# Two-layer conditioned transformer with convolution, attention and gated feed-forward

A Trainium2 kernel in Tile, and a series of changes to it. Each change is traced through the code, then its result is given.

The kernel keeps the residual stream `self.x` in eight SBUF tiles of 128 partitions by `T` = 776 columns: 512 latent tokens, a gap of eight, and 256 context tokens. Float32 operands of the large products are split into a high and a low half, and `mm3` adds three TensorE matmuls per 128-row step into a PSUM slot. In `start`, `mod_piece` accumulates modulation sums in four partition quadrants, transposes them and adds a bias, `rstd` broadcasts the inverse norm over the partitions, and `mod_in` builds the operands of the first products. Layer 0 then applies gated convolutions and a feed-forward, and layer 1 applies attention and a feed-forward on the latent tokens. Tracked reads and writes give the waits between engines, and `issue_after` adds queue order on one engine.

## The inputs

The reference program's inputs, by name, type and shape:

~~~text
x: float32 [1, 512, 1024]
c: float32 [1, 1024]
ctx: float32 [1, 256, 1024]
c_ctx: float32 [1024]
w_mod: float32 [2, 1024, 6144]
b_mod: float32 [2, 6144]
norm_mix: float32 [2, 1024]
norm_ffn: float32 [2, 1024]
w_in_ab: float32 [1, 1024, 2560]
conv_a: float32 [1, 3, 512]
conv_b: float32 [1, 31, 512]
conv_b_bias: float32 [1, 512]
ln_b_gain: float32 [1, 512]
ln_b_bias: float32 [1, 512]
w_out_ab: float32 [1, 1024, 1024]
w_qkv: float32 [1, 1024, 1536]
w_o: float32 [1, 1024, 1024]
sinks: float32 [1, 16]
w_up: float32 [2, 1024, 5632]
w_conv_ffn: float32 [2, 3, 5632]
w_down: float32 [2, 2816, 1024]
final_norm: float32 [1024]
~~~

## The kernel

This version passes the check below. Parts that the changes do not touch are left out, as marked.

~~~python
from collections import deque
from contextlib import ExitStack, contextmanager, nullcontext
from functools import partial
import numpy as np
import concourse.bacc as bacc
import concourse.bass as bass
import concourse.tile as tile
from concourse import mybir
from concourse.bass_utils import run_bass_kernel_spmd
F32 = mybir.dt.float32
BF16 = mybir.dt.bfloat16
F32R = mybir.dt.float32r
I32 = mybir.dt.int32
AF = mybir.ActivationFunctionType
ALU = mybir.AluOpType
PSUM = bass.MemoryType.PSUM
P = 128
DM = 1024
KT = DM // P
SEQ = 512
CTX = 256
GRID_W = 64
C0 = SEQ + 8
T = C0 + CTX
TW = 896
FF = 2816
NF = FF // P
HD = 64
NH = 16
NKV = 4
NB = 4
EPS = 1e-6
NEG = -1e30
SCALE = HD ** -0.5
LAT = (0, SEQ)
CTXS = (C0, T)
HALVES = [(0, SEQ // 2), (SEQ // 2, SEQ)]
CB_TAPS = 31
CB_PAD = 15
CB_W = CB_PAD + SEQ + CB_PAD + CTX + CB_PAD
CB_N = SEQ + CB_PAD + CTX
FEW = 3
DOWNS = {
# ... lines 44 to 46 left out
GROUPS = [list(range(i, j)) for i, j in ((0, 4), (4, 8), (8, 12), (12, 17), (17, 22))]
PARAMS = {}
# ... lines 49 to 55 left out
NPAR = _n
class Kern:
    def __init__(self, tc, a, out):
        self.tc, self.nc, self.a, self.out = tc, tc.nc, a, out
    def run(self):
        with ExitStack() as ctx:
            self.pool = lambda name, bufs=1, **k: ctx.enter_context(self.tc.tile_pool(name=name, bufs=bufs, **k))
# ... lines 63 to 93 left out
    def gap(self, slot):
        self.nc.vector.memset(slot[:, SEQ:C0], 0.0)
    def psum(self, stack, name, tiles):
        pool = stack.enter_context(self.tc.tile_pool(name=name, bufs=1, space=PSUM, reuse_waits="tile"))
        return {t: [pool.tile([P, w], F32, name=f"{t}{i}") for i in range(n)] for t, (n, w) in tiles.items()}
    @contextmanager
    def phase(self, name, side="left"):
        with self.tc.tile_pool(name=name, bufs=1, side=side, reuse_waits="tile") as p:
            yield p
    def setup(self):
# ... lines 104 to 108 left out
        self.par = self.cst.tile([P, NPAR + 64], F32, name="par")[:, :NPAR]
        self.x = [self.cst.tile([P, T], F32, name=f"x{k}") for k in range(KT)]
# ... lines 111 to 113 left out
        self.ident = self.cst.tile([P, P], F32, name="ident")
        nc.sync.dma_start(self.ident, a["ident"])
        self.onesm = self.cst.tile([P, P], F32, name="onesm")
        nc.vector.memset(self.onesm, 1.0)
        self.ones2 = self.cst.tile([P, 2], F32, name="ones2")
        nc.vector.memset(self.ones2, 1.0 / DM)
        self.ones2b = self.cst.tile([P, 2], F32, name="ones2b")
        nc.vector.memset(self.ones2b, 2.0 / DM)
        self.mod = self.cst.tile([P, 2, 48, 2], F32, name="mod")
        self.gain = self.cst.tile([P, 4, KT, 2], F32, name="gain")
        self.csil = self.cst.tile([P, KT, 2], F32, name="csil")
        nc.scalar.activation(self.csil, self.p("cc").rearrange("p (k c) -> p k c", c=2), AF.Silu)
    def p(self, name):
        lo, hi = PARAMS[name]
        return self.par[:, lo:hi]
    def turn(self, slots):
        self.slots, self.slot_i = slots, 0
    def taken(self):
        s = self.slot()
        i = self.slot_i % len(self.slots)
        return s, (self.slots[i:] + self.slots[:i])[:-1]
    def slot(self):
        s = self.slots[self.slot_i % len(self.slots)]
        self.slot_i += 1
        return s
    def split(self, src, hi, lo):
        self.act_mark = self.nc.scalar.copy(hi, src)
        self.mark = self.nc.vector.tensor_tensor(lo, src, hi.bitcast(F32), op=ALU.subtract)
    def weights(self, dram, n=1024, into=None):
        raw = self.wts.tile([P, 1024], F32, name="wraw", tag="wraw", bufs=3)
        self.nc.sync.dma_start(raw[:, :n], dram)
        hi, lo = into or (self.wts.tile([P, 1024], F32R, name=t, tag=t, bufs=3) for t in ("whi", "wlo"))
        self.split(raw[:, :n], hi[:, :n], lo[:, :n])
        return hi, lo
    def spare(self, i, n=1024, tags=("whi", "wlo")):
        return [self.ph.tile([P, n], F32R, name=t, tag=f"{t}{i}") for t in tags]
    def mm3(self, out, w, k, xh, xl, first, last, more=False):
        hi, lo = (t[:, k * P:(k + 1) * P] for t in w)
        mm = partial(self.nc.tensor.matmul, skip_group_check=more)
        mm(out, lo, xh, start=first, stop=False)
        mm(out, hi, xl, start=False, stop=False)
        self.product = mm(out, hi, xh, start=False, stop=last)
    def gemm(self, out, w, rhs, lo, hi, ks=None, ends=None):
        first, last = ends or (0, len(rhs) - 1)
        for k in range(len(rhs)) if ks is None else ks:
            xh, xl = rhs[k]
            self.mm3(out, w, k, xh[:, lo:hi], xl[:, lo:hi], k == first, k == last)
    def wide_gemm(self, slot, w, rhs, segs, ks=None, ends=None):
        for lo, hi in segs:
            self.gemm(slot[:, lo:hi], w, rhs, lo, hi, ks, ends)
    def places(self, segs):
        wide = self.slots[0].shape[1] > SEQ
        s = [self.slot() for _ in segs[:1 if wide else None]]
        if len(s) < len(segs):
            return [s[0][:, lo:hi] for lo, hi in segs]
        return [t[:, lo % C0:][:, :hi - lo] for t, (lo, hi) in zip(s, segs)]
    def side_by_side(self, slots, rhs, segs, last=None):
        turns = [(seg, slice(None)) for seg in segs]
        if last:
            turns[-1:] = [(segs[-1], slice(last)), (segs[-1], slice(last, None))]
        for seg, some in turns:
            lo, hi = seg
            for k, x in enumerate(rhs):
                xh, xl = (t[:, lo:hi] for t in x)
                for s, w in zip(slots[some], self.pre[some]):
                    wh, wl = (t[:, k * P:(k + 1) * P] for t in w)
                    self.nc.tensor.matmul(s[:, lo:hi], wl, xh, start=k == 0, stop=False)
                    self.nc.tensor.matmul(s[:, lo:hi], wh, xh, start=False, stop=False)
                for s, w in zip(slots[some], self.pre[some]):
                    wh = w[0][:, k * P:(k + 1) * P]
                    self.nc.tensor.matmul(s[:, lo:hi], wh, xl, start=False, stop=k == len(rhs) - 1)
    def mod_piece(self, l, lo, hi, at, dram, acc, tr, room):
        nc = self.nc
        for quarter in range(4):
            if quarter == 2:
                yield
            w = room(quarter)
            nc.sync.dma_start(w, dram[quarter])
            for kk in range(2):
                k = quarter * 2 + kk
                for j in range(4):
                    nc.tensor.matmul(
                        acc[32 * j:32 * j + 2, :], self.csil[:, k, :], w[:, kk, j * P:(j + 1) * P],
                        start=k == 0, stop=k == KT - 1,
                    )
        sb = self.tmp.tile([P, P], F32, name="modsb", tag="r", bufs=1)
        nc.scalar.copy(sb, acc)
        nc.tensor.transpose(tr, sb, self.ident)
        sb = self.tmp.tile([P, P], F32, name="modsb", tag="r", bufs=1)
        nc.scalar.copy(sb, tr)
        nc.vector.tensor_tensor(
            self.mod[:, l, lo:hi, :].rearrange("p (a b) c -> p a b c", a=2)[:, :, at:at + 2, :],
            sb.rearrange("p (a b c) -> p a b c", a=2, b=2)[:, :, :, 0:2],
            self.p("bmod")[:, l * 48 + lo:l * 48 + hi].rearrange("p (a b) -> p a b", a=2)[:, :, at:at + 2]
            .unsqueeze(3).broadcast_to([P, 2, 2, 2]), op=ALU.add)
        yield
    def mod_rows(self, l, j0, n, conds):
        nc = self.nc
        def row(j):
            pool, tag = ((self.ph, "wmod"), (self.tmp, "ss"))[j % 2]
            w = pool.tile([P, DM], F32, name="wmod", tag=tag, bufs=1)
            with self.tc.issue_after(self.mark.ins):
                nc.sync.dma_start(w, self.a["wmt"][l, j])
                for c in range(conds):
                    junk = self.tmp.tile([P, DM], BF16, name="junk", tag="rd", bufs=1)
                    col = self.mod[:, l, j, c:c + 1]
                    nc.vector.tensor_tensor_reduce(junk, w, self.cb[:, c, :], 1.0, 0.0, ALU.mult, ALU.add, col)
        def bias():
            nc.vector.tensor_tensor(
                self.mod[:, l, j0:j0 + n, 0:conds], self.mod[:, l, j0:j0 + n, 0:conds],
                self.p("bmod")[:, l * 48 + j0:l * 48 + j0 + n].unsqueeze(2).broadcast_to([P, n, conds]), op=ALU.add)
        self.todo.extend(partial(row, j) for j in range(j0, j0 + n))
        self.todo.append(bias)
    def make_gain(self, n, l, chunk, norm, k0, k1, conds=2):
        g = self.gain[:, n, k0:k1, 0:conds]
        self.nc.vector.scalar_tensor_tensor(
            g, self.mod[:, l, chunk * 8 + k0:chunk * 8 + k1, 0:conds], 1.0,
            norm[:, k0:k1].unsqueeze(2).broadcast_to([P, k1 - k0, conds]), op0=ALU.add, op1=ALU.mult,
        )
    def new_ss(self):
        self.ss = self.tmp.tile([P, DM], F32, name="ss", tag="ss", bufs=1)
    def square_in(self, k, lo, hi, sq=None):
        nc = self.nc
        if k == 0:
            nc.scalar.activation(self.ss[:, lo:hi], self.x[0][:, lo:hi], AF.Square)
            return
        if sq is None:
            sq = self.tmp.tile([P, T], F32, name="sq", tag="tA")[:, :hi - lo]
        nc.scalar.activation(sq, self.x[k][:, lo:hi], AF.Square)
        nc.vector.tensor_tensor(self.ss[:, lo:hi], self.ss[:, lo:hi], sq, op=ALU.add)
    def inverse(self, ss, chunks, ones2, comp, eng):
        nc = self.nc
        n = len(chunks)
        for i, c in enumerate(chunks):
            self.stats = nc.tensor.matmul(comp[:, 2 * i:2 * i + 2], ss[:, c:c + P], ones2, start=True, stop=True)
        v, y, t = (self.tmp.tile([P, 6], F32, name=g, tag=g)[:, :n] for g in ("rv", "ry", "rt"))
        means = comp[:, :2 * n].rearrange("p (n c) -> p n c", c=2)[:, :, 0:1].squeeze(2)
        self.means = nc.scalar.activation(v, means, AF.Copy, bias=EPS)
        eng.tensor_scalar(y.bitcast(I32), v.bitcast(I32), -0.5, float(0x5F3759DF), op0=ALU.mult, op1=ALU.add)
        for _ in range(3):
            eng.tensor_tensor(t, y, y, op=ALU.mult)
            eng.tensor_tensor(t, t, v, op=ALU.mult)
            eng.tensor_scalar(t, t, -0.5, 1.5, op0=ALU.mult, op1=ALU.add)
            eng.tensor_tensor(y, t, y, op=ALU.mult)
        return y
    def rstd(self, ss, segs, ones2, slot, eng=None, pool=None, project=None):
        nc = self.nc
        chunks = [c for lo, hi in segs for c in range(lo, hi, P)]
        n = len(chunks)
        o = slot
        off = segs[0][0] - segs[0][0] % C0
        y = self.inverse(ss, chunks, ones2, o[:, segs[0][0] - off:segs[0][0] - off + 2 * n], eng or nc.gpsimd)
        d = (pool or self.tmp).tile([P, n, P], F32, name="rd", tag="rd", bufs=1)
        nc.vector.tensor_tensor(
            d, self.ident.unsqueeze(1).broadcast_to([P, n, P]), y.unsqueeze(2).broadcast_to([P, n, P]), op=ALU.mult
        )
        if project:
            with self.tc.issue_after(self.stats.ins):
                next(project)
        i = 0
        with self.tc.issue_after(self.product.ins) if project else nullcontext():
            for lo, hi in segs:
                m = (hi - lo) // P
                nc.tensor.matmul(
                    o[:, lo - off:hi - off], self.onesm, d[:, i:i + m, :].rearrange("p n c -> p (n c)"), start=True, stop=True)
                i += m
        return o[:, segs[0][0] - off:segs[-1][1] - off]
    def new_h(self, n=TW):
        return [tuple(self.act.tile([P, n], F32R, name="h", tag=f"h{c}{k}") for c in "hl") for k in range(KT)]
    def mod_in(self, h, k, r, n, l, shift, segs, raw=None):
        nc = self.nc
        lo, hi = segs[0][0], segs[-1][1]
        xr = self.tmp.tile([P, T], F32, name="xr", tag="tB")
        nc.vector.tensor_tensor(xr[:, lo:hi], self.x[k][:, lo:hi], r, op=ALU.mult)
        t = self.tmp.tile([P, T], F32, name="ht", tag="tC") if raw is None else raw(k, lo)
        for s0, s1 in segs:
            c = 0 if s0 < SEQ else 1
            if s0 == C0 and len(segs) > 1:
                s0 = SEQ
            gain, add = self.gain[:, n, k, c:c + 1], self.mod[:, l, shift * 8 + k, c:c + 1]
            if k < 2:
                nc.scalar.activation(h[k][0][:, s0:s1], xr[:, s0:s1], AF.Identity, scale=gain, bias=add)
                nc.vector.tensor_scalar(t[:, s0:s1], xr[:, s0:s1], gain, add, op0=ALU.mult, op1=ALU.add)
            else:
                nc.scalar.activation(t[:, s0:s1], xr[:, s0:s1], AF.Identity, scale=gain, bias=add)
        if k < 2:
            nc.vector.tensor_tensor(h[k][1][:, lo:hi], t[:, lo:hi], h[k][0][:, lo:hi].bitcast(F32), op=ALU.subtract)
        else:
            self.split(t[:, lo:hi], h[k][0][:, lo:hi], h[k][1][:, lo:hi])
    def modulated(self, h, r, n, l, shift, seg, raw=None):
        for k in range(KT):
            self.mod_in(h, k, r, n, l, shift, [seg], raw)
    def gate_in(self, k, acc, l, chunk, lo, hi):
        c = 0 if lo < SEQ else 1
        self.nc.vector.scalar_tensor_tensor(
            self.x[k][:, lo:hi], acc, self.mod[:, l, chunk * 8 + k, c:c + 1],
            self.x[k][:, lo:hi], op0=ALU.mult, op1=ALU.add,
        )
    def conv3(self, acc, u, w, n):
        nc = self.nc
        nc.scalar.activation(acc[:, :n], u[:, :n], AF.Copy, scale=w[:, 1:2])
        for o, i, j in ((slice(1, n), slice(0, n - 1), 0), (slice(0, n - 1), slice(1, n), 2)):
            nc.vector.scalar_tensor_tensor(acc[:, o], u[:, i], w[:, j:j + 1], acc[:, o], op0=ALU.mult, op1=ALU.add)
    def project(self, w, n, rhs, segs, l, chunk, ms=range(KT), lead=0, late=0, few=(), room={}):
        def close(m, acc, seg):
            self.gate_in(m, acc, l, chunk, *seg)
            self.square_in(m, *seg)
# ... lines 321 to 342 left out
        for i, (m, ww) in enumerate(held):
            if i in few:
                yield
            with self.tc.issue_after(last.ins):
                acc, = self.places(segs[1:])
                self.gemm(acc, ww, rhs, *segs[1])
                close(m, acc, segs[1])
        yield
    def start(self, ph):
        nc, a = self.nc, self.a
        segs = [LAT, CTXS]
        self.new_ss()
        for k in range(KT):
            self.square_in(k, 0, T)
        sl = [self.slot() for _ in range(3)]
        ms = self.slot()
        nc.vector.memset(ms[:, 0:P], 0.0)
        def piece(q):
            room = lambda _: ph.tile([P, 2, 512], F32, name="wmod", tag="wmod", bufs=14)
            for _ in self.mod_piece(0, 0, 16, 2 * q, a["wm0"][q], ms[:, 0:P], ms[:, 768:768 + P], room):
                pass
            self.make_gain(0, 0, 1, self.p("nmix")[:, 0:8], 2 * q, 2 * q + 2)
        piece(0)
        rp = self.rstd(self.ss, segs, self.ones2, sl[0], eng=nc.vector, pool=ph)
        r = self.tmp.tile([P, T], F32, name="r", tag="ss", bufs=1)
        nc.scalar.copy(r, rp)
        room = [[ph.tile([P, DM], F32R, name=t) for t in ("whi0", "wlo0")], None, None]
        first = [self.weights(a["w_in"][m], into=room[m]) for m in range(3)]
        piece(1)
        h = self.new_h()
        for q in range(4):
            for k in (2 * q, 2 * q + 1):
                self.mod_in(h, k, r, 0, 0, 0, segs)
            for k in (2 * q, 2 * q + 1):
                for s, w in zip(sl, first):
                    self.wide_gemm(s, w, h, segs, [k])
            if q == 0:
                piece(2)
                piece(3)
        return h, sl
    def layer0_input(self, h, sl):
        a = self.a
        segs = [LAT, CTXS]
        self.cacc, self.taps, self.last, y = [None] * 4, [], None, [None] * 8
        self.glu(0, sl[0], sl[1])
        self.ahead = self.weights(a["w_in"][3])
        sl.append(self.tile_in(3, h, segs))
        self.glu(1, sl[2], sl[3])
        for j in (2, 3):
            self.glu(j, *[self.tile_in(m, h, segs) for m in (2 * j, 2 * j + 1)])
        gates = self.gates()
        for j in range(4):
            y[j] = self.conva(j, h, segs, gates)
        self.tap(120)
        self.make_gain(1, 0, 4, self.p("nffn")[:, 0:8], 0, 8)
        return y
    def gates(self):
        def room(quarter):
            return self.ph.tile([P, 2, 512], F32, name="wmod", tag=("whi0", "wlo0")[quarter % 2])
        for i in range(6):
            slot = self.slot()
            yield from self.mod_piece(
                0, 16 + 4 * i, 20 + 4 * i, 0, self.a["wm1"][i], slot[:, 0:P], slot[:, 768:768 + P], room)
    def layer0_output(self, y):
        w, segs = self.a["w_out"], [LAT, CTXS]
        half = slice(0, 4 * P)
        def place(m):
            return [self.act.tile([P, 4 * P], F32R, name="wo", tag=f"h{c}{m}") for c in "hl"]
# ... lines 411 to 432 left out
        self.tokens_in_turn(segs, project, (1, 0, 3), [up[0, 0], up[0, 1], up[1, 0]], 3)
    def tokens_in_turn(self, segs, project, norm, first, early=1, room=(), raw=None):
        self.pre = [self.weights(w) for w in first[:early]]
        next(project)
        self.h = self.new_h(-(-segs[-1][1] // P) * P)
        r = self.spread(segs[0], project)
        next(project)
        rest = first[early:]
        room = [None] * (len(rest) - len(room)) + list(room)
        self.pre += [self.weights(w, into=i) for w, i in zip(rest, room)]
        self.modulated(self.h, r, *norm, segs[0], raw)
        self.marks = self.mark, self.act_mark
        self.modulated(self.h, self.spread(segs[1]), *norm, segs[1], raw)
    def spread(self, seg, project=None):
        r = self.tmp.tile([P, SEQ], F32, name="r", tag="r", bufs=1)[:, :seg[1] - seg[0]]
        s, others = self.taken()
        self.turn(others)
        self.nc.scalar.copy(r, self.rstd(self.ss, [seg], self.ones2, s, project=project))
        i = self.slot_i % len(others)
        self.turn(others[i:] + others[:i] + [s])
        return r
    def tap(self, n):
        for _ in range(n):
            left = [j for j, t in enumerate(self.taps) if t]
            if not left:
                return
            other = [j for j in left if j != self.last] or left
            self.last = min(other, key=lambda j: (j // 2, -len(self.taps[j])))
            self.taps[self.last].popleft()()
    def do(self, n):
        for _ in range(min(n, len(self.todo))):
            self.todo.popleft()()
    def tile_in(self, m, h, segs):
        w = self.ahead
        if m < 19:
            self.ahead = self.weights(self.a["w_in"][m + 1])
        s = self.slot()
        self.wide_gemm(s, w, h, segs)
        self.tap(9)
        return s
    def glu(self, j, v, g):
        nc = self.nc
        sg = self.tmp.tile([P, T], F32, name="sg", tag="tB")
        sigmoid = nc.scalar.activation(sg, g[:, :T], AF.Sigmoid)
        if j == 3:
            with self.tc.issue_after(sigmoid.ins):
                nc.scalar.activation(self.tmp.tile([P, 1], F32, name="z", tag="z", bufs=4), self.ones2[:, 0:1], AF.Silu)
        ub = self.ph.tile([P, TW], F32, name="ub", tag=f"gh{4 + j}")[:, :CB_W]
# ... lines 481 to 485 left out
        acc = self.ph.tile([P, TW], F32, name="cacc", tag=f"gl{4 + j}")[:, :CB_N]
        self.cacc[j] = acc
        nc.scalar.activation(acc, ub[:, :CB_N], AF.Identity, scale=w[:, 0:1], bias=self.p("convbb")[:, j:j + 1])
        def tap(t):
            self.tapped = nc.vector.scalar_tensor_tensor(
                acc, ub[:, t:t + CB_N], w[:, t:t + 1], acc, op0=ALU.mult, op1=ALU.add)
        self.taps.append(deque(partial(tap, t) for t in range(1, CB_TAPS)))
        if j == 1:
            self.cs = self.ph.tile([P, TW], F32, name="cs", tag="cs")[:, :CB_N]
            self.taps[1].append(lambda: nc.gpsimd.tensor_tensor(self.cs, self.cacc[0], acc, op=ALU.add))
    def conva(self, j, h, segs, gates):
# ... lines 497 to 499 left out
        for m in range(3):
            s.append(self.tile_in(8 + 3 * j + m, h, segs))
            if m == 0:
                gc = self.tmp.tile([P, T], F32, name="gc", tag="tB")
                nc.scalar.copy(gc, s[0][:, :T])
            next(gates)
        z = self.tmp.tile([P, T], F32, name="z", tag="tA")
        nc.vector.tensor_tensor(z, s[1][:, :T], gc, op=ALU.mult)
        acc = self.tmp.tile([P, T], F32, name="acca", tag="tC")
        self.conv3(acc, z, w, T)
        ya = self.tmp.tile([P, T], F32, name="ya", tag="tB")
        nc.vector.tensor_tensor(ya, s[2][:, :T], acc, op=ALU.mult)
        return self.pair(j, ya, T, T)
    def pair(self, j, src, n, width):
        gh = self.ph.tile([P, -(-width // P) * P], F32R, name="gh", tag=f"gh{j}")
        gl = self.ph.tile([P, -(-width // P) * P], F32R, name="gl", tag=f"gl{j}")
        self.split(src[:, :n], gh[:, :n], gl[:, :n])
        return gh, gl
    def conv_norm(self, slot, out):
        nc = self.nc
        segs = [LAT, (SEQ + CB_PAD, CB_N)]
        ones = self.ph.tile([P, P], F32, name="ones")
        nc.vector.memset(ones, 2.0 / DM)
        self.new_ss()
        rs = [self.tmp.tile([P, SEQ], F32, name="r", tag="r", bufs=1), self.ph.tile([P, CTX], F32, name="r")]
        for i, (lo, hi) in enumerate(segs):
# ... lines 526 to 530 left out
            for j, acc in enumerate(self.cacc):
# ... lines 532 to 534 left out
                else:
                    sq = self.ph.tile([P, SEQ], F32, name="sqb", tag=("whi0", "wlo0")[j % 2])[:, :n]
# ... lines 537 to 541 left out
        def finish(j, i):
            (lo, hi), (d0, d1) = segs[i], (LAT, CTXS)[i]
            if i == 0:
                out[4 + j] = tuple(
                    self.ph.tile([P, TW], F32R, name=t, tag=tag)
                    for t, tag in (("gh", f"gh{4 + j}"), ("gl", ("gl8", "cs", "whi0", "wlo0")[j])))
            d = self.tmp.tile([P, SEQ], F32, name="dn", tag="tB")[:, :hi - lo]
            nc.vector.tensor_tensor(d, self.cacc[j][:, lo:hi], rs[i], op=ALU.mult)
            sb = self.tmp.tile([P, SEQ], F32, name="sb", tag="tC")[:, :hi - lo]
            nc.scalar.activation(sb, d, AF.Silu, scale=self.p("lng")[:, j:j + 1], bias=self.p("lnb")[:, j:j + 1])
            self.split(sb, *(t[:, d0:d1] for t in out[4 + j]))
# ... lines 553 to 555 left out
    def weight_sums(self):
        dma = self.nc.gpsimd.dma_start
        w = self.a["w_up"][1]
        add = dict(accum_op=ALU.add)
        self.sums = {}
        def pair(f):
            a11, a21, a12, a22 = (w[f, i, :, j:j + 512] for i, j in ((0, 0), (0, 512), (1, 0), (1, 512)))
            s1, s3 = (self.dram.tile([P, 512], F32, name=t, tag=f"{t}_{f}") for t in ("s1", "s3"))
            s24 = self.dram.tile([P, 1024], F32, name="s24", tag=f"s24_{f}")
            s2, s4 = s24[:, 0:512], s24[:, 512:1024]
            self.sums[f] = s1, s24, s3
            yield dma(s1, a21)
            yield dma(s3, a11)
            yield dma(s1, a22, **add)
            yield dma(s3, a21, **add)
            yield dma(s2, s1)
            yield dma(s2, a11, **add)
            yield dma(s4, s2)
            yield dma(s4, a12, **add)
        under = deque()
        todo = deque(range(FEW, NF))
        while todo or under:
            while todo and len(under) < 8:
                under.append(pair(todo.popleft()))
            for _ in range(len(under)):
                p = under.popleft()
                if next(p, p) is not p:
                    under.append(p)
                    yield
    def tick(self, src, n):
        t = self.nc.gpsimd.tensor_copy(self.tmp.tile([P, P], F32, name="tk", tag="tk", bufs=1)[:, 0:1], src[:, 0:1])
        with self.tc.issue_after(t.ins):
            for _ in range(n):
                next(self.summing, None)
    def load_seven(self, f):
        w = self.a["w_up"][1][f]
        s1, s24, s3 = self.sums[f]
        for parts in ((w[0][:, :512], s1), (s24,), (s3, w[1][:, :512]), (w[1][:, 512:],)):
            raw, n = self.wts.tile([P, 1024], F32, name="wraw", tag="wraw", bufs=3), 0
            for p in parts:
                self.nc.sync.dma_start(raw[:, n:n + p.shape[1]], p)
                n += p.shape[1]
            yield raw[:, :n]
    def next_seven(self, raws, out, first=False):
        for i, raw in enumerate(raws):
            if i == 0 and first:
                for j in range(2):
                    hi, lo = (self.ph.tile([P, SEQ], F32R, name=t, tag=f"{t}{4 + j}") for t in ("gh", "gl"))
                    self.split(raw[:, 512 * j:512 * j + 512], hi, lo)
                    out.append((hi, lo))
            else:
                if i == 3:
                    hi, lo = (self.act.tile([P, DM], F32R, name=f"{t}2") for t in ("whi", "wlo"))
                else:
                    hi, lo = (self.wts.tile([P, 1024], F32R, name=t, tag=t, bufs=3) for t in ("whi", "wlo"))
# ... lines 611 to 614 left out
    def seven(self, f, parts, h, then, early, late):
        nc = self.nc
        xa, va, ya = (self.slot()[:, :256] for _ in range(3))
        ua, ug = (self.ph.tile([P, SEQ], F32, name=n, tag=f"{n}{f % 2}") for n in ("ua", "ug"))
# ... lines 619 to 622 left out
        lo, hi = slice(0, 256), slice(256, 512)
        def product(acc, w, n, start=False):
            for k in range(4):
                self.mm3(acc, w, k, *b[n][k], start and k == 0, k == 3, not start)
# ... lines 627 to 648 left out
    def late_room(self, i):
        return [self.act.tile([P, DM], F32R, name=f"{t}{i}") for t in ("whi", "wlo")]
    def quarter_room(self, p):
        return [self.shifted(pool, t, p, F32R) for t, pool in (("th", self.act), ("tl", self.ph))]
    def shifted(self, pool, name, p, dtype):
        i, n = ((8, 1032), (0, 1024), (0, 1024), (0, 1144))[p]
        return pool.tile([P, n], dtype, name=name, tag=f"{name}{p}")[:, i:i + 1024]
    def ffn(self, l, segs, ng):
# ... lines 657 to 662 left out
        if l == 0:
            self.cb = self.ph.tile([P, 2, DM], F32, name="cb")
            nc.sync.dma_start(self.cb, a["cc_row"].partition_broadcast(P))
            def silu():
                with self.tc.issue_after(self.act_mark.ins):
                    nc.scalar.activation(self.cb, self.cb, AF.Silu)
            self.todo.append(silu)
            self.mod_rows(0, 40, 4, 2)
            self.mod_rows(0, 44, 4, 2)
            self.mod_rows(1, 0, 16, 2)
            self.todo.append(lambda: self.make_gain(2, 1, 1, self.p("nmix")[:, 8:16], 0, 8))
            self.mod_rows(1, 16, 24, 1)
            self.todo.append(lambda: self.make_gain(3, 1, 4, self.p("nffn")[:, 8:16], 0, 8, 1))
            self.mod_rows(1, 40, 8, 1)
        ups = [(f, part) for f in range(NF) for part in range(2)]
        if l:
            self.quarters()
        self.do(3)
        done = [self.slot() for _ in self.pre]
        self.side_by_side(done, h, segs, 4 if l else None)
        nf = len(done)
        if l == 0:
            self.summing = self.weight_sums()
            with self.tc.issue_after(self.marks[0].ins), self.tc.issue_after(self.marks[1].ins):
                ahead = self.weights(a["w_up"][l, ups[nf][0], ups[nf][1]], into=self.spare(0))
        else:
            ahead = []
            for _ in self.next_seven(self.load_seven(FEW), ahead, True):
                pass
        g = []
        def up(f):
            nonlocal ahead
            acc = []
            if l and f >= FEW:
                now, ahead = ahead, []
                then = self.next_seven(self.load_seven(f + 1), ahead) if f + 1 < NF else iter(())
                head = deque(partial(down, *t) for t in DOWNS.get(f, ()))
                fresh = any(f == grp[0] for grp in GROUPS)
                early = lambda: [head.popleft()() for _ in range(0 if fresh else len(head) // 2)]
                late = lambda: head and head.popleft()()
                u = self.seven(f, now, h, lambda: next(then, None), early, late)
                for t in head:
                    t()
            for part in range(2):
                i = 2 * f + part
                if i < nf:
                    s = done[i]
                elif l:
                    s = u[part]
                else:
                    w = ahead
                    if i + 1 < len(ups):
                        ahead = self.weights(a["w_up"][l, ups[i + 1][0], ups[i + 1][1]])
                    s = self.slot()
                    self.wide_gemm(s, w, h, whole)
                    self.do(1)
                t = self.tmp.tile([P, T], F32, name="cf", tag=("tA", "tB")[part])
                self.conv3(t, s, wc[:, l, 22 * part + f, :], n)
                acc.append(t)
                if l == 0 and i >= nf:
                    self.tick(t, 2)
            sg = self.tmp.tile([P, T], F32, name="sgf", tag="tC")
            nc.scalar.activation(sg[:, :n], acc[1][:, :n], AF.Silu)
            nc.vector.tensor_tensor(sg[:, :n], sg[:, :n], acc[0][:, :n], op=ALU.mult)
            g.append(self.pair(f % ng, sg, n, n))
        def down(grp, m):
            room = (self.spare(m % 3) if m % 3 < 2 else None) if l == 0 else self.late_room(m % 2)
            w = self.weights(a["w_down"][l][grp][m], len(GROUPS[grp]) * P, room)
            s = self.slot()
            self.wide_gemm(s, w, [g[f] for f in GROUPS[grp]], whole)
            for lo, hi in whole:
                self.gate_in(m, s[:, lo:hi], l, 5, lo, hi)
            if grp < 3:
                self.do(1)
            if l == 0:
                self.tick(self.x[m], 1)
        for grp, fs in enumerate(GROUPS):
            for f in fs:
                up(f)
                if l == 0 and grp and f == fs[0]:
                    for m in range(KT):
                        down(grp - 1, m)
        self.do(len(self.todo))
        self.new_ss()
        wd, last = a["w_down"][l][-1], g[GROUPS[-1][0]:]
        i = (GROUPS[-1][0] - 1) % ng
        def cb():
            t = self.ph.tile([P, 2, DM], F32R, name="wcb", tag="cb")
            return t[:, 0, :], t[:, 1, :]
# ... lines 752 to 772 left out
    def rope(self, s, tab):
        nc = self.nc
        q, t, y = (self.tmp.tile([P, T], F32, name="rp", tag=g)[:, :SEQ] for g in ("tA", "tB", "tC"))
        self.copied = nc.scalar.copy(q, s)
        for i in range(0, P, 64):
            nc.sync.dma_start(t[i:i + 32], q[i + 32:i + 64])
            nc.sync.dma_start(t[i + 32:i + 64], q[i:i + 32])
        nc.vector.tensor_tensor(y, q, tab[:, 0, :], op=ALU.mult)
        nc.vector.tensor_tensor(t, t, tab[:, 1, :], op=ALU.mult)
        nc.vector.tensor_tensor(y, y, t, op=ALU.add)
        return y
    def qkv(self):
# ... lines 785 to 787 left out
        tab = self.ph.tile([P, 2, SEQ], F32, name="tab")
        nc.sync.dma_start(tab, a["rope"])
        sink = self.ph.tile([P, P], F32, name="sink")[:, :NH]
        nc.sync.dma_start(sink, a["sinks"].partition_broadcast(P))
        nsink = self.ph.tile([P, P], F32, name="nsink")[:, :NH]
        nc.vector.tensor_scalar(nsink, sink, -1.0, None, op0=ALU.mult)
        wq = [self.pre[2], self.weights(a["w_q"][1], into=[
            self.ph.tile([P, DM], F32R, name="wq", tag=f"qs{i}") for i in (KT - 2, KT - 1)])]
# ... lines 796 to 798 left out
        for i, s in enumerate(sl):
            y = self.rope(s[:, :SEQ], tab)
            for j in range(2):
                hi, lo = (self.ph.tile([P, SEQ + CTX], F32R, name=f"k{c}{2 * i + j}") for c in "hl")
# ... lines 803 to 810 left out
        for i in range(KT):
            s = self.slot()
            self.gemm(s[:, :SEQ], wq[i] if i < 2 else self.weights(a["w_q"][i]), h, *LAT)
            pair = self.ph.tile([P, 2, SEQ], F32R, name="qs", tag=f"qs{i}")
# ... lines 815 to 821 left out
        with self.tc.issue_after(self.copied.ins):
            nc.scalar.activation(self.tmp.tile([P, 1], F32, name="z", tag="z", bufs=4), self.onesm[:, 0:1], AF.Exp)
# ... lines 824 to 826 left out
        mask = self.tmp.tile([P, 512], F32, name="mask", tag="rd", bufs=1)
        nc.sync.dma_start(mask, a["mask"][:, P:])
        for b in range(6):
# ... lines 830 to 837 left out
            t = self.ph.tile([P, NKV, HD], F32, name=f"v{b}")
# ... lines 839 to 842 left out
    def attention(self, qs, kk, vs, nsink, ps):
        nc, a = self.nc, self.a
        mask = self.core.tile([P, 640], F32, name="mask")
        nc.sync.dma_start(mask, a["mask"])
        o = [tuple(self.core.tile([P, SEQ], F32R, name=f"o{c}{k}") for c in "hl") for k in range(KT)]
# ... lines 848 to 851 left out
        def ahead(n):
            while len(ps) < n and heads:
                b, kv, g = heads.popleft()
                if (b, kv, g) == (NB - 1, 0, 0):
                    nc.gpsimd.memset(mask[:, 2 * P:4 * P], 0.0)
                ps.append(self.scores(len(ps), b, kv, g, qs, kk, mask, nsink, self.ps["s"][g % 2]))
        def project(m, ks=range(KT)):
            s = self.ps["av"][1][:, 256 * (m % 2):256 * (m % 2) + 256]
            if ks[0] == 0:
                with self.tc.issue_after(begun[m + 2][0].ins), self.tc.issue_after(begun[m + 2][1].ins):
                    self.wo = self.weights(a["w_o"][m])
            self.gemm(s, self.wo, o, *HALVES[0], ks)
            if ks[-1] == KT - 1:
                self.gate_in(m, s, 1, 2, *HALVES[0])
                self.square_in(m, *HALVES[0], self.tmp.tile([P, 256], F32, name="sq", tag="rd", bufs=1))
        for i, (b, kv) in enumerate(its):
            blocks = self.blocks(b)
            pt = []
            for step in range(len(blocks)):
                ahead(4 * i + 6 + min(step, 3))
                pt.append(self.transposed(step, ps[4 * i:4 * i + 4]))
                if i >= 14:
                    with self.tc.issue_after(self.turned_in.ins):
                        project(i - 8, range(2 * step, 2 * step + 2))
                if step:
                    self.weighted(i, step - 1, blocks, kv, pt[step - 1], vs)
            self.weighted(i, len(blocks) - 1, blocks, kv, pt[-1], vs)
            begun.append(self.scored)
            self.tick(pt[-1], 3)
            av = self.av(i)
            for gg in range(2):
                oh, ol = o[2 * kv + gg]
                self.split(av[:, gg * P:(gg + 1) * P], oh[:, b * P:(b + 1) * P], ol[:, b * P:(b + 1) * P])
            if 8 <= i < 14:
                project(i - 8)
        return o
    def blocks(self, b):
        return list(range(max(0, b - 1), min(NB - 1, b + 1) + 1)) + [4, 5]
    def av(self, it):
        return self.ps["av"][it % 2 if it < 8 else 0][:, 256 * (it // 2 % 2):256 * (it // 2 % 2) + 256]
    def scores(self, i, b, kv, g, qs, kk, mask, nsink, s):
# ... lines 893 to 902 left out
        if i % 10 < 6:
            sm = self.tmp.tile([P, T], F32, name="sm", tag=("tA", "tB", "tC")[i % 10 % 3])
        else:
            sm = self.core.tile([P, 768], F32, name="sm", tag=f"sm{i % 10}")
        nm, z = (self.tmp.tile([P, w], F32, name=t, tag=t, bufs=4)[:, :1] for t, w in (("nm", 32), ("z", 1)))
# ... lines 908 to 914 left out
    def transposed(self, i, ps):
        nc = self.nc
        pt = self.ps["pt"][i % 2]
        for g in range(4):
            self.turned_in = nc.tensor.transpose(pt[:, g * P:(g + 1) * P], ps[g][:, i * P:(i + 1) * P], self.ident)
        pool, tag = ((self.core, "pt0"), (self.core, "pt1"), (self.tmp, "r"))[i % 3]
        t = pool.tile([P, 512], F32, name="pt", tag=tag, bufs=1)
        nc.scalar.copy(t, pt)
        return t
    def weighted(self, it, i, blocks, kv, t, vs):
        av = self.av(it)
        for half in range(2):
            self.nc.tensor.matmul(
                av[64 * half:64 * half + 64, :], vs[blocks[i]][:, kv, :], t[:, 256 * half:256 * half + 256],
                start=i == 0, stop=i == len(blocks) - 1)
    def output(self, o):
        a = self.a
        w = a["w_up"][1]
        room = [[self.act.tile([P, DM], F32R, name=f"{t}{i}") for t in ("whi", "wlo")] for i in range(3)]
        self.raw = [self.shifted(self.act, "th", p, F32) for p in range(KT // 2)]
        def raw(k, lo):
            t = self.raw[k // 2]
            if k % 2 == 0:
                return t[:, 0:512]
            return t[:, 768:1024] if lo == 0 else t[:, 256:768]
# ... lines 940 to 942 left out
    def quarters(self):
        nc = self.nc
        self.th, self.tl = [], []
        for p, raw in enumerate(self.raw):
            b = raw.rearrange("p (q n) -> p q n", q=4)
            t, u = (self.tmp.tile([P, T], F32, name="qs", tag=g)[:, :SEQ] for g in ("tA", "tB"))
            nc.vector.tensor_tensor(
                t.rearrange("p (q n) -> p q n", q=2), b[:, 0:3:2, :], b[:, 1:2, :].broadcast_to([P, 2, 256]), op=ALU.subtract)
            nc.vector.scalar_tensor_tensor(u[:, :256], t[:, :256], -1.0, b[:, 2, :], op0=ALU.mult, op1=ALU.subtract)
            nc.vector.scalar_tensor_tensor(u[:, 256:], u[:, :256], -1.0, b[:, 3, :], op0=ALU.mult, op1=ALU.subtract)
            hi, lo = self.quarter_room(p)
            for i, src in enumerate((t, u)):
                self.split(src, hi[:, 512 * i:512 * i + 512], lo[:, 512 * i:512 * i + 512])
            self.th.append(hi)
            self.tl.append(lo)
    def turned(self, seg):
        nc = self.nc
        for k in range(KT):
            x = self.x[k][:, seg[0]:seg[1]]
            nc.scalar.activation(x, x, AF.Copy, scale=self.p("fin")[:, k:k + 1])
        slots = []
        for half in range(2):
            for c in range(*seg, P):
                slots.append(self.slot())
                for k in range(4):
                    nc.tensor.transpose(slots[-1][:, k * P:(k + 1) * P], self.x[4 * half + k][:, c:c + P], self.ident)
        return slots
    def final(self, seg, slots, y, both=True):
        nc = self.nc
        for i, s in enumerate(slots):
            half, c = divmod(i, 2)
            tag, bufs = (("tC", 2), ("tC", 2), ("r", 1), ("rd", 1))[i] if both else (("tA", "tB")[c], 2)
            o = self.tmp.tile([P, 512], F32, name="fo", tag=tag, bufs=bufs)
# ... lines 976 to 981 left out
def _rope_tables():
    rows = SEQ // GRID_W
    row = np.repeat(np.arange(rows), GRID_W).astype(np.float32)
    col = np.tile(np.arange(GRID_W), rows).astype(np.float32)
    nf = HD // 4
    inv = np.float32(10000.0) ** (-np.arange(nf, dtype=np.float32) / np.float32(nf))
    ang = np.concatenate([row[:, None] * inv, col[:, None] * inv], axis=-1).astype(np.float32)
    cos, sin = np.cos(ang).T, np.sin(ang).T
    t = np.stack([np.concatenate([cos, cos]), np.concatenate([-sin, sin])], axis=1).astype(np.float32)
    return np.ascontiguousarray(np.tile(t, (2, 1, 1)))
def _mask():
    i, j = np.arange(P)[:, None], np.arange(P)[None, :]
    prev = np.where(j >= i, 0.0, NEG)
    nxt = np.where(j <= i, 0.0, NEG)
    z = np.zeros((P, P))
    return np.concatenate([prev, z, nxt, np.zeros((P, CTX))], axis=1).astype(np.float32)
def _tiles(w):
    k, m = w.shape
    return np.ascontiguousarray(w.reshape(k // P, P, m // P, P).transpose(2, 1, 0, 3)).reshape(m // P, P, k)
def _cols(v, n):
    v = np.asarray(v)
    return np.moveaxis(v.reshape(*v.shape[:-1], n, P), -1, 0)
# ... lines 1004 to 1048 left out
def kernel(**inputs):
    arrays = _pack({n: np.asarray(v) for n, v in inputs.items()})
    nc = bacc.Bacc("TRN2", target_bir_lowering=False, num_devices=1, dynamic_dma_scratch_size=1024)
    a = {
        n: nc.dram_tensor(f"in_{n}", v.shape, mybir.dt.from_np(v.dtype), kind="ExternalInput").ap()
# ... lines 1054 to 1056 left out
    out = nc.dram_tensor("out_x", (SEQ, DM), F32, kind="ExternalOutput").ap()
# ... lines 1058 to 1063 left out
~~~

## The check

Each version is built for the chip and then run in the instruction-level simulator with its race detector on. The run must end, and the outputs must be finite and agree with the reference within bounds. A version can fail by a data race (a PSUM bank conflict among them), a semaphore race, a deadlock, NaN or inf, wrong values, a read of memory that it has not written, or a refusal by the build. The simulator fills memory that was never written with NaN and refuses most reads of bytes that still belong to an earlier tile. Tile gives a tile its slot at its first write; tiles of one tag take their slots in the order in which the code first writes them, while other ready work may be reordered; a deadlock over slots is found when the kernel is built.

## Change 1, to the kernel above

~~~diff
--- before.py
+++ after.py
@@ -138,7 +138,9 @@
         return s
     def split(self, src, hi, lo):
         self.act_mark = self.nc.scalar.copy(hi, src)
-        self.mark = self.nc.vector.tensor_tensor(lo, src, hi.bitcast(F32), op=ALU.subtract)
+        self.low(src, hi, lo)
+    def low(self, src, hi, lo, eng=None):
+        self.mark = (eng or self.nc.vector).tensor_tensor(lo, src, hi.bitcast(F32), op=ALU.subtract)
     def weights(self, dram, n=1024, into=None):
         raw = self.wts.tile([P, 1024], F32, name="wraw", tag="wraw", bufs=3)
         self.nc.sync.dma_start(raw[:, :n], dram)
@@ -198,7 +200,7 @@
                     )
         sb = self.tmp.tile([P, P], F32, name="modsb", tag="r", bufs=1)
         nc.scalar.copy(sb, acc)
-        nc.tensor.transpose(tr, sb, self.ident)
+        self.mod_turned = nc.tensor.transpose(tr, sb, self.ident)
         sb = self.tmp.tile([P, P], F32, name="modsb", tag="r", bufs=1)
         nc.scalar.copy(sb, tr)
         nc.vector.tensor_tensor(
@@ -256,7 +258,7 @@
             eng.tensor_scalar(t, t, -0.5, 1.5, op0=ALU.mult, op1=ALU.add)
             eng.tensor_tensor(y, t, y, op=ALU.mult)
         return y
-    def rstd(self, ss, segs, ones2, slot, eng=None, pool=None, project=None):
+    def rstd(self, ss, segs, ones2, slot, eng=None, pool=None, project=None, after=None):
         nc = self.nc
         chunks = [c for lo, hi in segs for c in range(lo, hi, P)]
         n = len(chunks)
@@ -271,7 +273,9 @@
             with self.tc.issue_after(self.stats.ins):
                 next(project)
         i = 0
-        with self.tc.issue_after(self.product.ins) if project else nullcontext():
+        if project:
+            after = self.product
+        with self.tc.issue_after(after.ins) if after else nullcontext():
             for lo, hi in segs:
                 m = (hi - lo) // P
                 nc.tensor.matmul(
@@ -356,29 +360,34 @@
             self.square_in(k, 0, T)
         sl = [self.slot() for _ in range(3)]
         ms = self.slot()
-        nc.vector.memset(ms[:, 0:P], 0.0)
+        nc.vector.memset(ms[:, 896:1024], 0.0)
         def piece(q):
             room = lambda _: ph.tile([P, 2, 512], F32, name="wmod", tag="wmod", bufs=14)
-            for _ in self.mod_piece(0, 0, 16, 2 * q, a["wm0"][q], ms[:, 0:P], ms[:, 768:768 + P], room):
+            for _ in self.mod_piece(0, 0, 16, 2 * q, a["wm0"][q], ms[:, 896:1024], ms[:, 896:1024], room):
                 pass
             self.make_gain(0, 0, 1, self.p("nmix")[:, 0:8], 2 * q, 2 * q + 2)
         piece(0)
-        rp = self.rstd(self.ss, segs, self.ones2, sl[0], eng=nc.vector, pool=ph)
-        r = self.tmp.tile([P, T], F32, name="r", tag="ss", bufs=1)
-        nc.scalar.copy(r, rp)
-        room = [[ph.tile([P, DM], F32R, name=t) for t in ("whi0", "wlo0")], None, None]
-        first = [self.weights(a["w_in"][m], into=room[m]) for m in range(3)]
-        piece(1)
+        r = self.rstd(self.ss, segs, self.ones2, ms, eng=nc.vector, pool=ph, after=self.mod_turned)
+        first, raws = [], []
+        for m in range(3):
+            raws.append(self.wts.tile([P, 1024], F32, name="wraw", tag="wraw", bufs=3))
+            nc.sync.dma_start(raws[m], a["w_in"][m])
+            first.append([ph.tile([P, DM], F32R, name=t) for t in ("whi0", "wlo0")] if m == 0 else
+                         [self.wts.tile([P, 1024], F32R, name=t, tag=t, bufs=3) for t in ("whi", "wlo")])
+            nc.scalar.copy(first[m][0], raws[m])
+        self.low(raws[0], *first[0])
+        self.low(raws[2], *first[2], nc.gpsimd)
         h = self.new_h()
         for q in range(4):
             for k in (2 * q, 2 * q + 1):
+                if k == 1:
+                    self.low(raws[1], *first[1])
+                    piece(1)
                 self.mod_in(h, k, r, 0, 0, 0, segs)
-            for k in (2 * q, 2 * q + 1):
                 for s, w in zip(sl, first):
                     self.wide_gemm(s, w, h, segs, [k])
-            if q == 0:
-                piece(2)
-                piece(3)
+            if q < 2:
+                piece(q + 2)
         return h, sl
     def layer0_input(self, h, sl):
         a = self.a
~~~

The change reworks `start` so that `r` is read straight from `ms`, the pieces use `ms[:, 896:1024]`, the three first weight splits are spread over engines, and products follow each `k`. Two things are to be checked: whether the low half `first[1][1]` is written before any `wide_gemm` reads it, and whether `r` in `ms` stays intact while `piece(1)` to `piece(3)` accumulate and transpose.

The loop over `m` writes all three high halves with `nc.scalar.copy(first[m][0], raws[m])`. Ahead of the `q` loop, `self.low(raws[0], *first[0])` and `self.low(raws[2], *first[2], nc.gpsimd)` write two low halves. The only writer of `first[1][1]` is `self.low(raws[1], *first[1])`, under `if k == 1:`.

At `k` = 0 the code calls `mod_in` and then `for s, w in zip(sl, first):`, which hands `first[1]` to `wide_gemm`. There `mm3` opens with `mm(out, lo, xh, start=first, stop=False)`, where `lo` is columns 0:128 of that `wlo` tile. Dependencies follow code order, so the subtraction waits for this read and nothing makes the matmul wait for the subtraction. The matmul reads 128 columns that were never written; a chip would multiply stale bytes.

At the second place the broadcast fills `ms` 0:512 and 520:776, and the pieces use 896:1024. Their `start` clears written-bits in the second bank, which by the Trainium skill (PSUM — Partial Sum Buffer) leaves data alone, so `r` survives.

Verdict: it reads memory that it has not written, or goes out of bounds.

Result: the version read memory that it had not written, or went out of bounds.

~~~text
RuntimeError: Attempt to read data for sbuf tensor wlo_219 (id: 45) accessed memory that's uninitialized
~~~

## Change 2, to the kernel above

~~~diff
--- before.py
+++ after.py
@@ -138,7 +138,9 @@
         return s
     def split(self, src, hi, lo):
         self.act_mark = self.nc.scalar.copy(hi, src)
-        self.mark = self.nc.vector.tensor_tensor(lo, src, hi.bitcast(F32), op=ALU.subtract)
+        self.low(src, hi, lo)
+    def low(self, src, hi, lo, eng=None):
+        self.mark = (eng or self.nc.vector).tensor_tensor(lo, src, hi.bitcast(F32), op=ALU.subtract)
     def weights(self, dram, n=1024, into=None):
         raw = self.wts.tile([P, 1024], F32, name="wraw", tag="wraw", bufs=3)
         self.nc.sync.dma_start(raw[:, :n], dram)
@@ -198,7 +200,7 @@
                     )
         sb = self.tmp.tile([P, P], F32, name="modsb", tag="r", bufs=1)
         nc.scalar.copy(sb, acc)
-        nc.tensor.transpose(tr, sb, self.ident)
+        self.mod_turned = nc.tensor.transpose(tr, sb, self.ident)
         sb = self.tmp.tile([P, P], F32, name="modsb", tag="r", bufs=1)
         nc.scalar.copy(sb, tr)
         nc.vector.tensor_tensor(
@@ -256,7 +258,7 @@
             eng.tensor_scalar(t, t, -0.5, 1.5, op0=ALU.mult, op1=ALU.add)
             eng.tensor_tensor(y, t, y, op=ALU.mult)
         return y
-    def rstd(self, ss, segs, ones2, slot, eng=None, pool=None, project=None):
+    def rstd(self, ss, segs, ones2, slot, eng=None, pool=None, project=None, after=None):
         nc = self.nc
         chunks = [c for lo, hi in segs for c in range(lo, hi, P)]
         n = len(chunks)
@@ -271,7 +273,9 @@
             with self.tc.issue_after(self.stats.ins):
                 next(project)
         i = 0
-        with self.tc.issue_after(self.product.ins) if project else nullcontext():
+        if project:
+            after = self.product
+        with self.tc.issue_after(after.ins) if after else nullcontext():
             for lo, hi in segs:
                 m = (hi - lo) // P
                 nc.tensor.matmul(
@@ -356,29 +360,36 @@
             self.square_in(k, 0, T)
         sl = [self.slot() for _ in range(3)]
         ms = self.slot()
-        nc.vector.memset(ms[:, 0:P], 0.0)
+        nc.vector.memset(ms[:, 896:1024], 0.0)
         def piece(q):
             room = lambda _: ph.tile([P, 2, 512], F32, name="wmod", tag="wmod", bufs=14)
-            for _ in self.mod_piece(0, 0, 16, 2 * q, a["wm0"][q], ms[:, 0:P], ms[:, 768:768 + P], room):
+            for _ in self.mod_piece(0, 0, 16, 2 * q, a["wm0"][q], ms[:, 896:1024], ms[:, 896:1024], room):
                 pass
             self.make_gain(0, 0, 1, self.p("nmix")[:, 0:8], 2 * q, 2 * q + 2)
         piece(0)
-        rp = self.rstd(self.ss, segs, self.ones2, sl[0], eng=nc.vector, pool=ph)
-        r = self.tmp.tile([P, T], F32, name="r", tag="ss", bufs=1)
-        nc.scalar.copy(r, rp)
-        room = [[ph.tile([P, DM], F32R, name=t) for t in ("whi0", "wlo0")], None, None]
-        first = [self.weights(a["w_in"][m], into=room[m]) for m in range(3)]
-        piece(1)
+        r = self.rstd(self.ss, segs, self.ones2, ms, eng=nc.vector, pool=ph, after=self.mod_turned)
+        first, raws = [], []
+        for m in range(3):
+            raws.append(self.wts.tile([P, 1024], F32, name="wraw", tag="wraw", bufs=3))
+            nc.sync.dma_start(raws[m], a["w_in"][m])
+            first.append([ph.tile([P, DM], F32R, name=t) for t in ("whi0", "wlo0")] if m == 0 else
+                         [self.wts.tile([P, 1024], F32R, name=t, tag=t, bufs=3) for t in ("whi", "wlo")])
+            nc.scalar.copy(first[m][0], raws[m])
+        self.low(raws[0], *first[0])
+        self.low(raws[2], *first[2], nc.gpsimd)
         h = self.new_h()
         for q in range(4):
             for k in (2 * q, 2 * q + 1):
                 self.mod_in(h, k, r, 0, 0, 0, segs)
-            for k in (2 * q, 2 * q + 1):
+                if k == 0:
+                    with self.tc.issue_after(self.mark.ins):
+                        self.low(raws[1], *first[1])
+                if k == 1:
+                    piece(1)
                 for s, w in zip(sl, first):
                     self.wide_gemm(s, w, h, segs, [k])
-            if q == 0:
-                piece(2)
-                piece(3)
+            if q < 2:
+                piece(q + 2)
         return h, sl
     def layer0_input(self, h, sl):
         a = self.a
~~~

The change makes `start` read `r` from `ms`, moves the pieces to `ms[:, 896:1024]`, and emits the low half of `raws[1]` after the first `mod_in`. Two things are to be checked: whether one 128-column range can serve each piece as both `acc` and `tr` beside `r`, and whether `first[1][1]` is written before the `k == 0` products read it.

Each piece adds eight matmuls per quadrant into rows `32 * j:32 * j + 2` of `ms[:, 896:1024]`, copies the range to `sb`, transposes `sb` back into it, and copies again. The transpose waits for the first copy, and the next piece's `start` write waits for the second. Other rows hold `memset` zeros or finite older transposes, and they end in columns that the slice `0:2` drops.

`r` spans 0:776, so no column is shared. Its context part lies in the same bank and its `start=True` clears written-bits there. `after=self.mod_turned` queues it behind piece 0's transpose, when that accumulation is complete. Pieces 1 to 3 stand later in the code and matmuls into one bank of a tile keep their code order, so their groups open after the broadcast; their `start` flags clear bits, not the data of `r`.

`self.low(raws[1], *first[1])` stands before `for s, w in zip(sl, first):` at `k` = 0. Its inputs, the DMA into `raws[1]` and the copy into `first[1][0]`, come earlier. The mark in force is the GpSimd subtraction, so `issue_after` adds no edge to this VectorE instruction; the tracked write of `wlo` makes the product wait.

Verdict: it passes the check.

Result: the version passed the check.

## Change 3, on top of change 2

~~~diff
--- before.py
+++ after.py
@@ -273,9 +273,7 @@
             with self.tc.issue_after(self.stats.ins):
                 next(project)
         i = 0
-        if project:
-            after = self.product
-        with self.tc.issue_after(after.ins) if after else nullcontext():
+        with self.tc.issue_after(self.product.ins) if project else nullcontext():
             for lo, hi in segs:
                 m = (hi - lo) // P
                 nc.tensor.matmul(
@@ -360,10 +358,10 @@
             self.square_in(k, 0, T)
         sl = [self.slot() for _ in range(3)]
         ms = self.slot()
-        nc.vector.memset(ms[:, 896:1024], 0.0)
+        nc.vector.memset(ms[:, 0:P], 0.0)
         def piece(q):
             room = lambda _: ph.tile([P, 2, 512], F32, name="wmod", tag="wmod", bufs=14)
-            for _ in self.mod_piece(0, 0, 16, 2 * q, a["wm0"][q], ms[:, 896:1024], ms[:, 896:1024], room):
+            for _ in self.mod_piece(0, 0, 16, 2 * q, a["wm0"][q], ms[:, 0:P], ms[:, 768:768 + P], room):
                 pass
             self.make_gain(0, 0, 1, self.p("nmix")[:, 0:8], 2 * q, 2 * q + 2)
         piece(0)
~~~

The change returns the pieces in `start` to `ms[:, 0:P]` and `ms[:, 768:768 + P]` and makes `rstd` ignore its `after` argument. Two things are to be checked: whether the broadcast matmuls into `ms` stay behind `piece(0)`'s reads without that edge, and whether the columns of `ms` that hold `r` keep their values until the last `mod_in` reads them.

Called from `start`, `rstd` has no `project`, so its broadcast matmuls run under `nullcontext()`. They write `ms` 0:512 and 520:776. Piece 0 reads `ms[:, 0:P]` and `ms[:, 768:768 + P]` through two scalar copies. Both ranges overlap the broadcast, at 0:128 and at 768:776, and the copies stand earlier in the code, so write-after-read waits hold the matmuls back. This place holds without the edge.

`rstd` returns `ms` columns 0:776 themselves, and no copy is taken. `mod_in` multiplies by them for each `k` from 0 to 7, while `piece(1)` stands after the call for `k` = 1. Its accumulation writes rows 0, 1, 32, 33, 64, 65, 96 and 97 of columns 0:128, so modulation sums replace the inverse norms of the first 128 latent tokens there. Its transpose then overwrites columns 768:776 in all rows, the last eight context tokens.

From `k` = 2 on, `xr` is `x` times these values, and pieces 2 and 3 overwrite them again. The `w_in` products carry the wrong scale into the latent output.

Verdict: it gives wrong values.

Result: the version gave wrong values.

~~~text
output 0 (1, 512, 1024): relative error 6.132e-01 (under 2e-2 is asked for); farthest at (0, 2, 90): 84.05596923828125 for -104.90508270263672
~~~

## Change 4, on top of change 2

~~~diff
--- before.py
+++ after.py
@@ -184,25 +184,26 @@
                 for s, w in zip(slots[some], self.pre[some]):
                     wh = w[0][:, k * P:(k + 1) * P]
                     self.nc.tensor.matmul(s[:, lo:hi], wh, xl, start=False, stop=k == len(rhs) - 1)
-    def mod_piece(self, l, lo, hi, at, dram, acc, tr, room):
+    def mod_piece(self, l, lo, hi, at, dram, acc, tr, room, after=None):
         nc = self.nc
         for quarter in range(4):
             if quarter == 2:
                 yield
             w = room(quarter)
             nc.sync.dma_start(w, dram[quarter])
-            for kk in range(2):
-                k = quarter * 2 + kk
-                for j in range(4):
-                    nc.tensor.matmul(
-                        acc[32 * j:32 * j + 2, :], self.csil[:, k, :], w[:, kk, j * P:(j + 1) * P],
-                        start=k == 0, stop=k == KT - 1,
-                    )
+            with self.tc.issue_after(after.ins) if after else nullcontext():
+                for kk in range(2):
+                    k = quarter * 2 + kk
+                    for j in range(4):
+                        nc.tensor.matmul(
+                            acc[32 * j:32 * j + 2, :], self.csil[:, k, :], w[:, kk, j * P:(j + 1) * P],
+                            start=k == 0, stop=k == KT - 1,
+                        )
         sb = self.tmp.tile([P, P], F32, name="modsb", tag="r", bufs=1)
         nc.scalar.copy(sb, acc)
         self.mod_turned = nc.tensor.transpose(tr, sb, self.ident)
         sb = self.tmp.tile([P, P], F32, name="modsb", tag="r", bufs=1)
-        nc.scalar.copy(sb, tr)
+        self.mod_copied = nc.scalar.copy(sb, tr)
         nc.vector.tensor_tensor(
             self.mod[:, l, lo:hi, :].rearrange("p (a b) c -> p a b c", a=2)[:, :, at:at + 2, :],
             sb.rearrange("p (a b c) -> p a b c", a=2, b=2)[:, :, :, 0:2],
@@ -258,14 +259,14 @@
             eng.tensor_scalar(t, t, -0.5, 1.5, op0=ALU.mult, op1=ALU.add)
             eng.tensor_tensor(y, t, y, op=ALU.mult)
         return y
-    def rstd(self, ss, segs, ones2, slot, eng=None, pool=None, project=None, after=None):
+    def rstd(self, ss, segs, ones2, slot, eng=None, project=None):
         nc = self.nc
         chunks = [c for lo, hi in segs for c in range(lo, hi, P)]
         n = len(chunks)
         o = slot
         off = segs[0][0] - segs[0][0] % C0
         y = self.inverse(ss, chunks, ones2, o[:, segs[0][0] - off:segs[0][0] - off + 2 * n], eng or nc.gpsimd)
-        d = (pool or self.tmp).tile([P, n, P], F32, name="rd", tag="rd", bufs=1)
+        d = self.tmp.tile([P, n, P], F32, name="rd", tag="rd", bufs=1)
         nc.vector.tensor_tensor(
             d, self.ident.unsqueeze(1).broadcast_to([P, n, P]), y.unsqueeze(2).broadcast_to([P, n, P]), op=ALU.mult
         )
@@ -273,9 +274,7 @@
             with self.tc.issue_after(self.stats.ins):
                 next(project)
         i = 0
-        if project:
-            after = self.product
-        with self.tc.issue_after(after.ins) if after else nullcontext():
+        with self.tc.issue_after(self.product.ins) if project else nullcontext():
             for lo, hi in segs:
                 m = (hi - lo) // P
                 nc.tensor.matmul(
@@ -301,7 +300,7 @@
             else:
                 nc.scalar.activation(t[:, s0:s1], xr[:, s0:s1], AF.Identity, scale=gain, bias=add)
         if k < 2:
-            nc.vector.tensor_tensor(h[k][1][:, lo:hi], t[:, lo:hi], h[k][0][:, lo:hi].bitcast(F32), op=ALU.subtract)
+            self.low(t[:, lo:hi], h[k][0][:, lo:hi], h[k][1][:, lo:hi])
         else:
             self.split(t[:, lo:hi], h[k][0][:, lo:hi], h[k][1][:, lo:hi])
     def modulated(self, h, r, n, l, shift, seg, raw=None):
@@ -361,26 +360,38 @@
         sl = [self.slot() for _ in range(3)]
         ms = self.slot()
         nc.vector.memset(ms[:, 896:1024], 0.0)
-        def piece(q):
+        def piece(q, after=None):
             room = lambda _: ph.tile([P, 2, 512], F32, name="wmod", tag="wmod", bufs=14)
-            for _ in self.mod_piece(0, 0, 16, 2 * q, a["wm0"][q], ms[:, 896:1024], ms[:, 896:1024], room):
+            for _ in self.mod_piece(0, 0, 16, 2 * q, a["wm0"][q], ms[:, 896:1024], ms[:, 896:1024], room, after):
                 pass
             self.make_gain(0, 0, 1, self.p("nmix")[:, 0:8], 2 * q, 2 * q + 2)
-        piece(0)
-        r = self.rstd(self.ss, segs, self.ones2, ms, eng=nc.vector, pool=ph, after=self.mod_turned)
+        chunks = [c for lo, hi in segs for c in range(lo, hi, P)]
+        y = self.inverse(self.ss, chunks, self.ones2, ms[:, 0:2 * len(chunks)], nc.vector)
+        piece(0, self.stats)
+        d = ph.tile([P, len(chunks), P], F32, name="rd", tag="rd")
+        rd = nc.vector.tensor_tensor(
+            d, self.ident.unsqueeze(1).broadcast_to(d.shape), y.unsqueeze(2).broadcast_to(d.shape), op=ALU.mult)
+        with self.tc.issue_after(self.mod_turned.ins):
+            for lo, hi in segs:
+                i, j = lo // P, (hi - lo) // P
+                nc.tensor.matmul(ms[:, lo:hi], self.onesm, d[:, i:i + j, :].rearrange("p n c -> p (n c)"), start=True, stop=True)
+        r = ms[:, 0:T]
         first, raws = [], []
         for m in range(3):
             raws.append(self.wts.tile([P, 1024], F32, name="wraw", tag="wraw", bufs=3))
             nc.sync.dma_start(raws[m], a["w_in"][m])
             first.append([ph.tile([P, DM], F32R, name=t) for t in ("whi0", "wlo0")] if m == 0 else
                          [self.wts.tile([P, 1024], F32R, name=t, tag=t, bufs=3) for t in ("whi", "wlo")])
-            nc.scalar.copy(first[m][0], raws[m])
-        self.low(raws[0], *first[0])
+            with self.tc.issue_after((self.mod_copied if m else self.means).ins):
+                nc.scalar.copy(first[m][0], raws[m])
+        with self.tc.issue_after(rd.ins):
+            self.low(raws[0], *first[0])
         self.low(raws[2], *first[2], nc.gpsimd)
         h = self.new_h()
         for q in range(4):
             for k in (2 * q, 2 * q + 1):
-                self.mod_in(h, k, r, 0, 0, 0, segs)
+                with self.tc.issue_after(self.mark.ins) if k == 1 else nullcontext():
+                    self.mod_in(h, k, r, 0, 0, 0, segs)
                 if k == 0:
                     with self.tc.issue_after(self.mark.ins):
                         self.low(raws[1], *first[1])
~~~

The change issues `inverse` ahead of `piece(0)`, inlines the broadcast of `r` into `start`, and orders copies, subtractions and matmuls with further `issue_after` edges. Two things are to be checked: whether the edges on `stats`, `means`, `mod_copied`, `rd` and `mark` form no cycle with data or slot waits, and whether statistics, piece results and `r` share `ms` without overwriting live values.

`piece(0, self.stats)` follows the last of the six statistics matmuls. The copy into `first[0][0]` follows `means`, the other two copies follow `mod_copied`, and `self.low(raws[0], *first[0])` follows `rd`. At `k` = 0 `mod_in` sets `mark` through `self.low`; the low half of `raws[1]` follows it, and VectorE work of `mod_in` for `k` = 1 follows that.

Every target stands earlier in the code than its followers, as does every data producer. Slot waits point back too: `wraw` has three tiles in three slots, each `modsb` is last read before the next is written, and the 15th and 16th `wmod` tiles of 14 slots wait for piece 0's first two quarters. No circle closes.

Statistics take `ms` 0:12, which `means` reads before `y`, `d` and the broadcast exist. `520 // 128` is 4, so the context uses blocks 4 and 5 of `d`. The broadcast follows `mod_turned`, and matmuls complete in program order (the Trainium skill, TensorE: Matmul & The Clock Gate), so its bit-clearing meets a finished group. Pieces 1 to 3 stand after it in the code and matmuls into one bank of a tile keep their code order, so their groups open later. The pieces' 896:1024 never touches `r` in 0:776.

Verdict: it passes the check.

Result: the version passed the check.
